# A change to a kernel

A Trainium2 kernel in Tile. Each change is traced through the code before it is run; then its result is given, and at the end why.

## The reference

~~~python
import jax, jax.numpy as jnp
from jax import lax
import numpy as np
D_MODEL = 2048
BATCH = 1
SEQ = 256
DEPTH = 1
N_MIXERS = 2
EXPAND = 2
BRANCH_WIDTH = EXPAND * D_MODEL
SC_WIDTH = 3
LRU_CONV_WIDTH = 4
LRU_HEAD_DIM = 256
LRU_HEADS = BRANCH_WIDTH // LRU_HEAD_DIM
RGLRU_C = 8.0
N_CONV_LAYERS = (DEPTH + 1) // N_MIXERS
N_LRU_LAYERS = DEPTH // N_MIXERS
EPS = 1e-6
kernel_name = "hybrid_shortconv_rglru_adaln"
def rmsnorm(x, g):
    xf = x.astype(jnp.float32)
    y = xf * lax.rsqrt(jnp.mean(xf * xf, axis=-1, keepdims=True) + EPS)
    return (y * g.astype(jnp.float32)).astype(x.dtype)
def adaln(h, c, w, b):
    mod = jnp.einsum('bd,df->bf', jax.nn.silu(c), w) + b
    shift, scale, gate = jnp.split(mod, 3, axis=-1)
    h = h * (1.0 + scale[:, None, :]) + shift[:, None, :]
    return h, gate
def causal_depthwise_conv(u, w):
    width, e = w.shape
    rhs = w[:, None, :].astype(u.dtype)
    return lax.conv_general_dilated(
        u, rhs, window_strides=(1,), padding=[(width - 1, 0)],
        dimension_numbers=('NWC', 'WIO', 'NWC'), feature_group_count=e)
def short_conv_mixer(h, w_in, conv_w, w_out):
    proj = jnp.einsum('bsd,de->bse', h, w_in)
    b_gate, c_gate, v, g = jnp.split(proj, 4, axis=-1)
    u = causal_depthwise_conv(c_gate * v, conv_w)
    y = b_gate * u * jax.nn.silu(g)
    return jnp.einsum('bse,ed->bsd', y, w_out)
def _linear_recurrence_combine(left, right):
    a_l, b_l = left
    a_r, b_r = right
    return a_l * a_r, a_r * b_l + b_r
def rglru_mixer(h, w_in, conv_w, conv_b, w_a, b_a, w_x, b_x, lam, w_out):
    proj = jnp.einsum('bsd,de->bse', h, w_in)
    v, g = jnp.split(proj, 2, axis=-1)
    v = causal_depthwise_conv(v, conv_w) + conv_b
    bsz, seq, e = v.shape
    n_heads, head_dim = w_a.shape[0], w_a.shape[1]
    vh = v.reshape(bsz, seq, n_heads, head_dim)
    r = jax.nn.sigmoid(jnp.einsum('bshi,hij->bshj', vh, w_a) + b_a).reshape(bsz, seq, e)
    i = jax.nn.sigmoid(jnp.einsum('bshi,hij->bshj', vh, w_x) + b_x).reshape(bsz, seq, e)
    log_a = -RGLRU_C * r.astype(jnp.float32) * jax.nn.softplus(-lam.astype(jnp.float32))
    a = jnp.exp(log_a)
    norm_mult = jnp.sqrt(-jnp.expm1(2.0 * log_a))
    b = norm_mult * (i * v).astype(jnp.float32)
    _, hs = lax.associative_scan(_linear_recurrence_combine, (a, b), axis=1)
    y = hs.astype(h.dtype) * jax.nn.silu(g)
    return jnp.einsum('bse,ed->bsd', y, w_out)
def setup_inputs(seed: int = 0) -> dict:
    key = jax.random.key(seed)
    ks = jax.random.split(key, 24)
    D, E, H, Dh = D_MODEL, BRANCH_WIDTH, LRU_HEADS, LRU_HEAD_DIM
    nA, nB = N_CONV_LAYERS, N_LRU_LAYERS
    f32 = jnp.float32
    n = lambda k, shape, s: jax.random.normal(k, shape, f32) * s
    x = jax.random.normal(ks[0], (BATCH, SEQ, D), f32)
    c = jax.random.normal(ks[1], (BATCH, D), f32)
    norm_g = 1.0 + n(ks[2], (DEPTH, D), 0.02)
    ada_w = n(ks[3], (DEPTH, D, 3 * D), 0.5 * D ** -0.5)
    ada_b = n(ks[4], (DEPTH, 3 * D), 0.02)
    sc_w_in = n(ks[5], (nA, D, 4 * E), D ** -0.5)
    sc_conv_w = n(ks[6], (nA, SC_WIDTH, E), SC_WIDTH ** -0.5)
    sc_w_out = n(ks[7], (nA, E, D), E ** -0.5)
    lru_w_in = n(ks[8], (nB, D, 2 * E), D ** -0.5)
    lru_conv_w = n(ks[9], (nB, LRU_CONV_WIDTH, E), LRU_CONV_WIDTH ** -0.5)
    lru_conv_b = n(ks[10], (nB, E), 0.02)
    lru_w_a = n(ks[11], (nB, H, Dh, Dh), Dh ** -0.5)
    lru_b_a = n(ks[12], (nB, H, Dh), 0.02)
    lru_w_x = n(ks[13], (nB, H, Dh, Dh), Dh ** -0.5)
    lru_b_x = n(ks[14], (nB, H, Dh), 0.02)
    a_pow_c = jax.random.uniform(ks[15], (nB, E), f32, minval=0.9, maxval=0.999)
    a0 = a_pow_c ** (1.0 / RGLRU_C)
    lru_lambda = jnp.log(a0) - jnp.log1p(-a0)
    lru_w_out = n(ks[16], (nB, E, D), E ** -0.5)
    final_g = 1.0 + n(ks[17], (D,), 0.02)
    return {
        "x": x, "c": c, "norm_g": norm_g, "ada_w": ada_w, "ada_b": ada_b,
        "sc_w_in": sc_w_in, "sc_conv_w": sc_conv_w, "sc_w_out": sc_w_out,
        "lru_w_in": lru_w_in, "lru_conv_w": lru_conv_w, "lru_conv_b": lru_conv_b,
        "lru_w_a": lru_w_a, "lru_b_a": lru_b_a, "lru_w_x": lru_w_x, "lru_b_x": lru_b_x,
        "lru_lambda": lru_lambda, "lru_w_out": lru_w_out, "final_g": final_g,
    }
def reference(x, c, norm_g, ada_w, ada_b, sc_w_in, sc_conv_w, sc_w_out,
              lru_w_in, lru_conv_w, lru_conv_b, lru_w_a, lru_b_a, lru_w_x, lru_b_x,
              lru_lambda, lru_w_out, final_g):
    for layer in range(DEPTH):
        j = layer // N_MIXERS
        h = rmsnorm(x, norm_g[layer])
        h, gate = adaln(h, c, ada_w[layer], ada_b[layer])
        if layer % N_MIXERS == 0:
            y = short_conv_mixer(h, sc_w_in[j], sc_conv_w[j], sc_w_out[j])
        else:
            y = rglru_mixer(h, lru_w_in[j], lru_conv_w[j], lru_conv_b[j],
                            lru_w_a[j], lru_b_a[j], lru_w_x[j], lru_b_x[j],
                            lru_lambda[j], lru_w_out[j])
        x = x + gate[:, None, :] * y
    return rmsnorm(x, final_g)
_drawn_inputs = setup_inputs
def setup_inputs(seed=0):
    import zlib
    import numpy as np
    out = dict(_drawn_inputs(seed))
    spreads = {}
    factors = {'norm_g': 5.944, 'ada_b': 2.767, 'final_g': 2.829}
    for name, (base, spread) in spreads.items():
        noise = np.random.default_rng([zlib.crc32(name.encode()), seed]).standard_normal(out[name].shape)
        drawn = base * np.exp(spread * noise) if base else spread * noise
        out[name] = __import__('jax').numpy.asarray(drawn.astype(out[name].dtype))
    for name, factor in factors.items():
        out[name] = (out[name] * factor).astype(out[name].dtype)
    return out
~~~

## The kernel

This version passes the check below.

~~~python
from contextlib import ExitStack
import concourse.bass as bass
import concourse.tile as tile
from concourse import mybir
from concourse._compat import with_exitstack
from concourse.masks import make_identity
F32 = mybir.dt.float32
F32R = mybir.dt.float32r
AF = mybir.ActivationFunctionType
ALU = mybir.AluOpType
P = 128
D = 2048
E = 4096
T = 256
KT = D // P
NCT = E // P
TT = T // P
EPS = 1e-6
NS = 12
HALF = 6
GROUPS = [2, 2, 3, 4, 5]
SLOT = 2048
@with_exitstack
def short_conv_layer(ctx: ExitStack, tc: tile.TileContext, x, c, norm_g, ada_w, ada_b, w_in, conv_w, w_out, final_g, out):
    nc = tc.nc
    PSUM = bass.MemoryType.PSUM
    const = ctx.enter_context(tc.tile_pool(name="const", bufs=1))
    wpool = ctx.enter_context(tc.tile_pool(name="wpool", bufs=3))
    psum = ctx.enter_context(tc.tile_pool(name="psum", bufs=6, space=PSUM))
    hpool = ctx.enter_context(tc.tile_pool(name="hpool", bufs=1, side="right"))
    rows1 = const.tile([80, P], F32, tag="rows1", name="rows1")
    rows2 = const.tile([96, P], F32, tag="rows2", name="rows2")
    nc.sync.dma_start(rows1[0:16, :], c.rearrange("o (k p) -> (o k) p", p=P))
    nc.sync.dma_start(rows1[16:32, :], norm_g.rearrange("o (k p) -> (o k) p", p=P))
    nc.sync.dma_start(rows1[32:80, :], ada_b.rearrange("o (k p) -> (o k) p", p=P))
    nc.sync.dma_start(rows2[:, :], conv_w.rearrange("w (k p) -> (w k) p", p=P))
    xt = []
    for t in range(TT):
        xx = wpool.tile([P, SLOT], F32, tag="raw", name=f"x{t}", bufs=5)
        nc.sync.dma_start(xx, x[t * P : (t + 1) * P, :])
        xt.append(xx)
    ident = const.tile([P, P], F32, tag="ident", name="ident")
    make_identity(nc, ident)
    ones = const.tile([P, P], F32, tag="ones", name="ones")
    nc.vector.memset(ones, 1.0)
    eps_t = const.tile([P, 1], F32, tag="eps", name="eps_t")
    nc.vector.memset(eps_t, EPS)
    ssq = const.tile([P, TT], F32, tag="ssq", name="ssq")
    rstd = const.tile([P, TT], F32, tag="rstd", name="rstd")
    for t in range(TT):
        junk = wpool.tile([P, SLOT], F32, tag="raw", name=f"junk{t}", bufs=5)
        nc.scalar.activation(junk, xt[t], AF.Square, accum_out=ssq[:, t : t + 1])
    nc.scalar.activation(rstd, ssq, AF.Sqrt, bias=eps_t, scale=1.0 / D)
    nc.vector.reciprocal(rstd, rstd)
    for t in range(TT):
        nc.vector.tensor_scalar_mul(xt[t], xt[t], rstd[:, t : t + 1])
    vec = const.tile([P, 80], F32, tag="vec", name="vec")
    cw = const.tile([P, 96], F32, tag="cw", name="cw")
    for rows, n, dst in ((rows1, 80, vec), (rows2, 96, cw)):
        tp = psum.tile([P, 512], F32, tag="sm", name="tp_v", bufs=2)
        nc.tensor.transpose(tp[:, :n], rows[:n, :], ident[:n, :n])
        nc.vector.tensor_copy(dst, tp[:, :n])
    sc_ = const.tile([P, KT], F32, tag="silu", name="silu_c")
    nc.scalar.activation(sc_, vec[:, 0:16], AF.Silu)
    gT = vec[:, 16:32]
    b_shift = vec[:, 32:48]
    b_scale = vec[:, 48:64]
    shift = const.tile([P, KT], F32, tag="shift", name="shift")
    scale = const.tile([P, KT], F32, tag="scale", name="scale")
    hT = hpool.tile([P, KT, 2 * T], F32R, tag="big", name="hT")
    n_split = [0]
    def split(raw, n, pool_share=0):
        hi = wpool.tile([P, SLOT], F32R, tag="hi", name="hi")
        lo = wpool.tile([P, SLOT], F32R, tag="lo", name="lo")
        n_split[0] += 1
        eng = nc.gpsimd if pool_share and n_split[0] % pool_share == 0 else nc.vector
        nc.scalar.copy(hi[:, :n], raw[:, :n])
        eng.tensor_tensor(out=lo[:, :n], in0=raw[:, :n], in1=hi[:, :n].bitcast(F32), op=ALU.subtract)
        return hi, lo
    def mm_in(dst, wh, wl, k, first, last, whole_first):
        hh = hT[:, k, 0:T]
        hl = hT[:, k, T : 2 * T]
        nc.tensor.matmul(dst, wh, hh, start=first and whole_first, stop=False, skip_group_check=True)
        nc.tensor.matmul(dst, wh, hl, start=False, stop=False, skip_group_check=True)
        nc.tensor.matmul(dst, wl, hh, start=False, stop=last, skip_group_check=True)
    def conv(ct, u, cv):
        nc.scalar.activation(u, cv, AF.Copy, scale=cw[:, 64 + ct : 65 + ct])
        nc.vector.scalar_tensor_tensor(
            out=u[:, 1:T], in0=cv[:, 0 : T - 1], scalar=cw[:, 32 + ct : 33 + ct], in1=u[:, 1:T], op0=ALU.mult, op1=ALU.add
        )
        nc.vector.scalar_tensor_tensor(
            out=u[:, 2:T], in0=cv[:, 0 : T - 2], scalar=cw[:, ct : ct + 1], in1=u[:, 2:T], op0=ALU.mult, op1=ALU.add
        )
    accp = tc.alloc_tile_pool(name="accp", bufs=1, side="right")
    acc = accp.tile([P, 4, NS, T], F32, tag="acc", name="acc")
    adap = tc.alloc_tile_pool(name="adap", bufs=2)
    k0 = 0
    for g, nk in enumerate(GROUPS):
        w = nk * P
        kk = {2: 8, 3: 4, 4: 4, 5: 2}[nk]
        gv = adap.tile([P, 2, 5 * P], F32, tag="gv", name="gv")
        for part in range(2):
            col = part * D + k0 * P
            for j in range(0, KT, kk):
                at = adap.tile([P, SLOT], F32, tag="at", name="at", bufs=3)
                at3 = at[:, : kk * w].rearrange("p (k f) -> p k f", k=kk)
                nc.sync.dma_start(at3, ada_w[0, j * P : (j + kk) * P, col : col + w].rearrange("(k p) f -> p k f", p=P))
                for i in range(kk):
                    s = sc_[:, j + i : j + i + 1]
                    if j + i == 0:
                        nc.vector.tensor_scalar_mul(gv[:, part, :w], at3[:, i, :], s)
                    else:
                        nc.vector.scalar_tensor_tensor(
                            out=gv[:, part, :w], in0=at3[:, i, :], scalar=s, in1=gv[:, part, :w], op0=ALU.mult, op1=ALU.add
                        )
        ps = psum.tile([P, 512], F32, tag="sm", name="ps_g", bufs=2)
        for part in range(2):
            for i in range(nk):
                j = part * nk + i
                nc.tensor.matmul(ps[:, j : j + 1], gv[:, part, i * P : (i + 1) * P], ones[:, 0:1], start=True, stop=True)
        ks = slice(k0, k0 + nk)
        nc.vector.tensor_tensor(out=shift[:, ks], in0=ps[:, 0:nk], in1=b_shift[:, ks], op=ALU.add)
        nc.vector.tensor_tensor(out=scale[:, ks], in0=ps[:, nk : 2 * nk], in1=b_scale[:, ks], op=ALU.add)
        nc.vector.scalar_tensor_tensor(
            out=scale[:, ks], in0=scale[:, ks], scalar=1.0, in1=gT[:, ks], op0=ALU.add, op1=ALU.mult
        )
        for k in range(k0, k0 + nk):
            tp = psum.tile([P, 512], F32, tag="sm", name="tp_h", bufs=2)
            for t in range(TT):
                nc.tensor.transpose(tp[:, t * P : (t + 1) * P], xt[t][:, k * P : (k + 1) * P], ident)
            hf = const.tile([P, T], F32, tag="hf", name="hf", bufs=2)
            nc.vector.tensor_scalar(
                out=hf, in0=tp[:, :T], scalar1=scale[:, k : k + 1], scalar2=shift[:, k : k + 1], op0=ALU.mult, op1=ALU.add
            )
            nc.scalar.copy(hT[:, k, 0:T], hf)
            nc.vector.tensor_tensor(out=hT[:, k, T : 2 * T], in0=hf, in1=hT[:, k, 0:T].bitcast(F32), op=ALU.subtract)
        for half in range(NS // HALF):
            for q in (1, 2, 3, 0):
                col = q * E + half * HALF * P
                banks = [psum.tile([P, 512], F32, tag="mm", name="mm_s") for _ in range(HALF // 2)]
                for s0 in range(0, nk, 2):
                    sk = min(2, nk - s0)
                    n = sk * HALF * P
                    raw = wpool.tile([P, SLOT], F32, tag="raw", name="raw", bufs=5)
                    r = (k0 + s0) * P
                    nc.sync.dma_start(
                        raw[:, :n].rearrange("p (k f) -> p k f", k=sk),
                        w_in[0, r : r + sk * P, col : col + HALF * P].rearrange("(k p) f -> p k f", p=P),
                    )
                    hi, lo = split(raw, n, 3)
                    for i in range(sk):
                        for m in range(HALF):
                            o = (i * HALF + m) * P
                            dst = banks[m // 2][:, (m % 2) * T : (m % 2 + 1) * T]
                            mm_in(dst, hi[:, o : o + P], lo[:, o : o + P], k0 + s0 + i, s0 + i == 0, s0 + i == nk - 1, m % 2 == 0)
                for b in range(HALF // 2):
                    a = acc[:, q, half * HALF + 2 * b : half * HALF + 2 * b + 2, :].rearrange("p a t -> p (a t)")
                    if g == 0:
                        nc.scalar.copy(a, banks[b])
                    else:
                        nc.vector.tensor_tensor(out=a, in0=banks[b], in1=a, op=ALU.add)
        k0 += nk
    adap.release()
    ysp = ctx.enter_context(tc.tile_pool(name="ysp", bufs=1))
    ys = ysp.tile([P, NS, 2, T], F32R, tag="ys", name="ys")
    for ct in range(0, NS, 2):
        cq, vq, gq, bq = (acc[:, q, ct : ct + 2, :] for q in (1, 2, 3, 0))
        nc.gpsimd.tensor_tensor(out=cq, in0=cq, in1=vq, op=ALU.mult)
        nc.scalar.activation(gq, gq, AF.Silu)
        for j in range(2):
            conv(ct + j, vq[:, j, :], cq[:, j, :])
        nc.gpsimd.tensor_tensor(out=gq, in0=gq, in1=bq, op=ALU.mult)
        nc.vector.tensor_tensor(out=vq, in0=vq, in1=gq, op=ALU.mult)
        nc.scalar.copy(ys[:, ct : ct + 2, 0, :], vq)
        nc.vector.tensor_tensor(
            out=ys[:, ct : ct + 2, 1, :], in0=vq, in1=ys[:, ct : ct + 2, 0, :].bitcast(F32), op=ALU.subtract
        )
    accp.release()
    yrp = ctx.enter_context(tc.tile_pool(name="yrp", bufs=1, side="right"))
    tmp = ctx.enter_context(tc.tile_pool(name="tmp", bufs=1))
    yr = yrp.tile([P, NCT - NS, 2, T], F32R, tag="yr", name="yr")
    gate = yrp.tile([P, D], F32, tag="gate", name="gate")
    nc.sync.dma_start(gate, ada_b[0:1, 2 * D : 3 * D].partition_broadcast(P))
    gate_todo = [(dc, j) for dc in range(4) for j in range(0, KT, 4)]
    gacc = [None]
    def gate_piece():
        if not gate_todo:
            return
        dc, j = gate_todo.pop(0)
        at = wpool.tile([P, SLOT], F32, tag="raw", name="at_g", bufs=5)
        at3 = at.rearrange("p (k f) -> p k f", k=4)
        col = 2 * D + dc * 512
        nc.sync.dma_start(at3, ada_w[0, j * P : (j + 4) * P, col : col + 512].rearrange("(k p) f -> p k f", p=P))
        if j == 0:
            gacc[0] = tmp.tile([P, 512], F32, tag="gacc", name="gacc")
        ga = gacc[0]
        for i in range(4):
            s = sc_[:, j + i : j + i + 1]
            if j + i == 0:
                nc.vector.tensor_scalar_mul(ga, at3[:, i, :], s)
            else:
                nc.vector.scalar_tensor_tensor(out=ga, in0=at3[:, i, :], scalar=s, in1=ga, op0=ALU.mult, op1=ALU.add)
        if j + 4 == KT:
            ps = psum.tile([P, 512], F32, tag="sm", name="ps_gate", bufs=2)
            nc.tensor.matmul(ps, ones, ga, start=True, stop=True)
            gd = gate[:, dc * 512 : (dc + 1) * 512]
            nc.vector.tensor_tensor(out=gd, in0=ps, in1=gd, op=ALU.add)
    KP = 8
    n_piece = 0
    for ct in range(NS, NCT, 2):
        got = {}
        for q in (1, 2, 3, 0):
            bank = psum.tile([P, 512], F32, tag="mm", name="mm_b")
            col = q * E + ct * P
            for kp in range(0, KT, KP):
                raw = wpool.tile([P, SLOT], F32, tag="raw", name="raw", bufs=5)
                nc.sync.dma_start(
                    raw.rearrange("p (k f) -> p k f", k=KP),
                    w_in[0, kp * P : (kp + KP) * P, col : col + 2 * P].rearrange("(k p) f -> p k f", p=P),
                )
                hi, lo = split(raw, SLOT)
                for m in range(2):
                    for i in range(KP):
                        o = (i * 2 + m) * P
                        mm_in(bank[:, m * T : (m + 1) * T], hi[:, o : o + P], lo[:, o : o + P], kp + i, kp + i == 0, kp + i == KT - 1, m == 0)
                n_piece += 1
                if n_piece % 4 == 2:
                    gate_piece()
            if q == 1:
                cv = tmp.tile([P, 2 * T], F32, tag="cv", name="cv", bufs=2)
                nc.scalar.copy(cv, bank)
            elif q == 2:
                nc.vector.tensor_tensor(out=cv, in0=bank, in1=cv, op=ALU.mult)
                u = tmp.tile([P, 2, T], F32, tag="u", name="u")
                for j in range(2):
                    conv(ct + j, u[:, j, :], cv[:, j * T : (j + 1) * T])
            elif q == 3:
                sg = tmp.tile([P, 2, T], F32, tag="sg", name="sg")
                nc.scalar.activation(sg, bank.rearrange("p (a t) -> p a t", a=2), AF.Silu)
                nc.gpsimd.tensor_tensor(out=u, in0=u, in1=sg, op=ALU.mult)
            else:
                y0 = ct - NS
                nc.vector.tensor_tensor(out=u, in0=bank.rearrange("p (a t) -> p a t", a=2), in1=u, op=ALU.mult)
                nc.scalar.copy(yr[:, y0 : y0 + 2, 0, :], u)
                nc.vector.tensor_tensor(
                    out=yr[:, y0 : y0 + 2, 1, :], in0=u, in1=yr[:, y0 : y0 + 2, 0, :].bitcast(F32), op=ALU.subtract
                )
    while gate_todo:
        gate_piece()
    big = hpool.tile([P, 4, D], F32, tag="big", name="big")
    fg = big[:, 2, :]
    for t in range(TT):
        nc.sync.dma_start(big[:, t, :], x[t * P : (t + 1) * P, :])
    nc.sync.dma_start(fg, final_g.rearrange("(o d) -> o d", o=1).partition_broadcast(P))
    fsq = const.tile([P, TT, 4], F32, tag="fsq", name="fsq")
    EP = 4
    for dc in range(4):
        dcs = slice(dc * 512, (dc + 1) * 512)
        po = [psum.tile([P, 512], F32, tag="mm", name="mm_o") for _ in range(TT)]
        for ep in range(0, NCT, EP):
            raw = wpool.tile([P, SLOT], F32, tag="raw", name="raw", bufs=5)
            nc.sync.dma_start(
                raw.rearrange("p (k f) -> p k f", k=EP),
                w_out[0, ep * P : (ep + EP) * P, dcs].rearrange("(k p) f -> p k f", p=P),
            )
            hi, lo = split(raw, SLOT)
            for t in range(TT):
                for i in range(EP):
                    ct = ep + i
                    y = ys[:, ct] if ct < NS else yr[:, ct - NS]
                    yh = y[:, 0, t * P : (t + 1) * P]
                    yl = y[:, 1, t * P : (t + 1) * P]
                    o = slice(i * 512, (i + 1) * 512)
                    nc.tensor.matmul(po[t], yh, hi[:, o], start=ct == 0, stop=False)
                    nc.tensor.matmul(po[t], yh, lo[:, o], start=False, stop=False)
                    nc.tensor.matmul(po[t], yl, hi[:, o], start=False, stop=ct == NCT - 1)
        for t in range(TT):
            r = big[:, t, dcs]
            pr = big[:, 3, (dc % 2) * 1024 + t * 512 : (dc % 2) * 1024 + (t + 1) * 512]
            nc.vector.tensor_tensor(out=pr, in0=po[t], in1=gate[:, dcs], op=ALU.mult)
            nc.vector.tensor_tensor(out=r, in0=r, in1=pr, op=ALU.add)
            nc.scalar.activation(pr, r, AF.Square, accum_out=fsq[:, t, dc : dc + 1])
    for t in range(TT):
        fs = const.tile([P, 1], F32, tag="fs", name="fs", bufs=2)
        nc.vector.reduce_sum(fs, fsq[:, t, :], axis=mybir.AxisListType.X)
        nc.scalar.activation(fs, fs, AF.Sqrt, bias=eps_t, scale=1.0 / D)
        nc.vector.reciprocal(fs, fs)
        for dh in range(2):
            dd = slice(dh * 1024, (dh + 1) * 1024)
            nc.vector.scalar_tensor_tensor(
                out=big[:, t, dd], in0=big[:, t, dd], scalar=fs, in1=fg[:, dd], op0=ALU.mult, op1=ALU.mult
            )
            nc.sync.dma_start(out[t * P : (t + 1) * P, dd], big[:, t, dd])
_INS = ["x", "c", "norm_g", "ada_w", "ada_b", "sc_w_in", "sc_conv_w", "sc_w_out", "final_g"]
def kernel(**inputs):
    import numpy as _np
    import concourse.bacc as _bacc
    from concourse.bass_utils import run_bass_kernel_spmd as _run
    nc = _bacc.Bacc("TRN2", target_bir_lowering=False, num_devices=1)
    arrays, args = {}, []
    for name in _INS:
        a = _np.ascontiguousarray(inputs[name])
        if name in ("x", "sc_conv_w"):
            a = a.reshape(a.shape[1:])
        arrays[f"in_{name}_dram"] = a
        args.append(nc.dram_tensor(f"in_{name}_dram", a.shape, mybir.dt.from_np(a.dtype), kind="ExternalInput").ap())
    args.append(nc.dram_tensor("out_0_dram", (T, D), F32, kind="ExternalOutput").ap())
    with tile.TileContext(nc) as tc:
        short_conv_layer(tc, *args)
    r = _run(nc, [arrays], core_ids=[0])
    return r.results[0]["out_0_dram"].reshape(1, T, D)
~~~

## The check

Each version is built for the chip and then run in the instruction-level simulator with its race detector on. The run must end, and the outputs must be finite and agree with the reference within bounds. A version can fail by a data race, a semaphore race, a deadlock, NaN or inf, wrong values, a read of memory that it has not written, or a refusal by the build. The simulator fills memory that was never written with NaN and refuses most reads of bytes that still belong to an earlier tile. Tile gives a tile its slot at its first write; tiles of one tag take their slots in the order in which the code first writes them, while other ready work may be reordered; a deadlock over slots is found when the kernel is built. The race detector takes semaphore waits and drains, with what follows from them, as order. Queue order serves between TensorE's matmuls and transposes, except in the row-tile case below; on another engine it does not order a compute instruction's write after an earlier compute instruction's read, whatever the distance. It also counts as data races, when nothing orders them, two engines on one PSUM bank and 32-partition quadrant, reads included; two matmuls from different row tiles of one tiling mode into one bank and quadrant; and two Pool instructions in which different Q7 cores both read or both write the same 16 partitions, the cores being counted from each operand's start partition. A wait on an engine's compute instruction covers its earlier compute instructions. Most reads of SBUF or PSUM bytes last written under another tensor's name are refused, padding included.

## Change 1, to the kernel above

~~~diff
--- before.py
+++ after.py
@@ -16,10 +16,39 @@
 NCT = E // P
 TT = T // P
 EPS = 1e-6
-NS = 12
-HALF = 6
-GROUPS = [2, 2, 3, 4, 5]
+CHUNKS = [6, 5, 5]
+NS = sum(CHUNKS)
+ADA = [1, 1, 2, 2, 2, 2, 2, 2, 2]
 SLOT = 2048
+ASLOT = 1024
+QUARTERS = (1, 2, 3, 0)
+def plan():
+    rate = 0.34e6
+    steps, done, ready = [], {}, []
+    load, pe, group = 8.0, 0.0, 0
+    parts = [(ch, q) for ch in range(len(CHUNKS)) for q in QUARTERS]
+    def ada():
+        nonlocal load, group
+        steps.append(("ada", group))
+        load += ADA[group] * 2 * D * P * 4 / rate + 0.3
+        ready.extend([load + 4.0] * ADA[group])
+        group += 1
+    ada()
+    while any(done.get(p, 0) < KT for p in parts):
+        for p in parts:
+            lo = done.get(p, 0)
+            if lo == KT:
+                continue
+            while group < len(ADA) and (len(ready) <= lo or load + ADA[group] * 2 * D * P * 4 / rate < pe - 4.0):
+                ada()
+            pe = max(pe, ready[lo])
+            hi = sum(r <= pe for r in ready)
+            n = (hi - lo) * CHUNKS[p[0]]
+            steps.append(("mm", *p, lo, hi))
+            done[p] = hi
+            load += n * P * P * 4 / rate
+            pe = max(pe, load + 3.0 - n * 0.2) + n * 0.328
+    return steps
 @with_exitstack
 def short_conv_layer(ctx: ExitStack, tc: tile.TileContext, x, c, norm_g, ada_w, ada_b, w_in, conv_w, w_out, final_g, out):
     nc = tc.nc
@@ -28,61 +57,76 @@
     wpool = ctx.enter_context(tc.tile_pool(name="wpool", bufs=3))
     psum = ctx.enter_context(tc.tile_pool(name="psum", bufs=6, space=PSUM))
     hpool = ctx.enter_context(tc.tile_pool(name="hpool", bufs=1, side="right"))
+    def raw_tile(name):
+        return wpool.tile([P, SLOT], F32, tag="raw", name=name, bufs=3)
     rows1 = const.tile([80, P], F32, tag="rows1", name="rows1")
     rows2 = const.tile([96, P], F32, tag="rows2", name="rows2")
     nc.sync.dma_start(rows1[0:16, :], c.rearrange("o (k p) -> (o k) p", p=P))
+    xt = [raw_tile(f"x{t}") for t in range(TT)]
+    for t in range(TT):
+        for dh in range(2):
+            dd = slice(dh * (D // 2), (dh + 1) * (D // 2))
+            nc.sync.dma_start(xt[t][:, dd], x[t * P : (t + 1) * P, dd])
     nc.sync.dma_start(rows1[16:32, :], norm_g.rearrange("o (k p) -> (o k) p", p=P))
     nc.sync.dma_start(rows1[32:80, :], ada_b.rearrange("o (k p) -> (o k) p", p=P))
-    nc.sync.dma_start(rows2[:, :], conv_w.rearrange("w (k p) -> (w k) p", p=P))
-    xt = []
-    for t in range(TT):
-        xx = wpool.tile([P, SLOT], F32, tag="raw", name=f"x{t}", bufs=5)
-        nc.sync.dma_start(xx, x[t * P : (t + 1) * P, :])
-        xt.append(xx)
     ident = const.tile([P, P], F32, tag="ident", name="ident")
     make_identity(nc, ident)
     ones = const.tile([P, P], F32, tag="ones", name="ones")
     nc.vector.memset(ones, 1.0)
     eps_t = const.tile([P, 1], F32, tag="eps", name="eps_t")
     nc.vector.memset(eps_t, EPS)
-    ssq = const.tile([P, TT], F32, tag="ssq", name="ssq")
+    ssq = const.tile([P, 2, TT], F32, tag="ssq", name="ssq")
     rstd = const.tile([P, TT], F32, tag="rstd", name="rstd")
+    junk = wpool.tile([P, SLOT], F32, tag="hi", name="junk")
     for t in range(TT):
-        junk = wpool.tile([P, SLOT], F32, tag="raw", name=f"junk{t}", bufs=5)
-        nc.scalar.activation(junk, xt[t], AF.Square, accum_out=ssq[:, t : t + 1])
-    nc.scalar.activation(rstd, ssq, AF.Sqrt, bias=eps_t, scale=1.0 / D)
+        for dh in range(2):
+            dd = slice(dh * (D // 2), (dh + 1) * (D // 2))
+            nc.scalar.activation(junk[:, dd], xt[t][:, dd], AF.Square, accum_out=ssq[:, dh, t : t + 1])
+    nc.vector.tensor_tensor(out=rstd, in0=ssq[:, 0, :], in1=ssq[:, 1, :], op=ALU.add)
+    nc.scalar.activation(rstd, rstd, AF.Sqrt, bias=eps_t, scale=1.0 / D)
     nc.vector.reciprocal(rstd, rstd)
-    for t in range(TT):
-        nc.vector.tensor_scalar_mul(xt[t], xt[t], rstd[:, t : t + 1])
+    for dh in range(2):
+        dd = slice(dh * (D // 2), (dh + 1) * (D // 2))
+        for t in range(TT):
+            nc.vector.tensor_scalar_mul(xt[t][:, dd], xt[t][:, dd], rstd[:, t : t + 1])
+    hT = hpool.tile([P, KT, 2 * T], F32R, tag="big", name="hT")
+    hh_ = hT[:, :, 0:T]
+    hl_ = hT[:, :, T : 2 * T]
+    x0 = const.tile([P, T], F32, tag="x0", name="x0")
     vec = const.tile([P, 80], F32, tag="vec", name="vec")
     cw = const.tile([P, 96], F32, tag="cw", name="cw")
-    for rows, n, dst in ((rows1, 80, vec), (rows2, 96, cw)):
+    silu_c = const.tile([P, KT], F32, tag="silu", name="silu_c")
+    def turn(rows, n, lo, dst):
         tp = psum.tile([P, 512], F32, tag="sm", name="tp_v", bufs=2)
-        nc.tensor.transpose(tp[:, :n], rows[:n, :], ident[:n, :n])
-        nc.vector.tensor_copy(dst, tp[:, :n])
-    sc_ = const.tile([P, KT], F32, tag="silu", name="silu_c")
-    nc.scalar.activation(sc_, vec[:, 0:16], AF.Silu)
+        nc.tensor.transpose(tp[:, : n - lo], rows[lo:n, :], ident[lo:n, lo:n])
+        nc.vector.tensor_copy(dst, tp[:, : n - lo])
+    turn(rows1, 16, 0, vec[:, 0:16])
+    nc.scalar.activation(silu_c, vec[:, 0:16], AF.Silu)
+    for k in range(0, KT, 2):
+        tp = psum.tile([P, 2, T], F32, tag="sm", name="tp_x", bufs=2)
+        for i in range(2):
+            for t in range(TT):
+                nc.tensor.transpose(tp[:, i, t * P : (t + 1) * P], xt[t][:, (k + i) * P : (k + i + 1) * P], ident)
+        if k == 0:
+            nc.scalar.copy(x0, tp[:, 0, :])
+        nc.scalar.copy(hh_[:, k : k + 2, :], tp)
+        nc.vector.tensor_tensor(
+            out=hl_[:, k : k + 2, :], in0=tp, in1=hh_[:, k : k + 2, :].bitcast(F32), op=ALU.subtract
+        )
+    turn(rows1, 80, 0, vec)
     gT = vec[:, 16:32]
     b_shift = vec[:, 32:48]
     b_scale = vec[:, 48:64]
+    nc.sync.dma_start(rows2[:, :], conv_w.rearrange("w (k p) -> (w k) p", p=P))
+    turn(rows2, 96, 0, cw)
     shift = const.tile([P, KT], F32, tag="shift", name="shift")
     scale = const.tile([P, KT], F32, tag="scale", name="scale")
-    hT = hpool.tile([P, KT, 2 * T], F32R, tag="big", name="hT")
-    n_split = [0]
-    def split(raw, n, pool_share=0):
+    def split(raw, n):
         hi = wpool.tile([P, SLOT], F32R, tag="hi", name="hi")
         lo = wpool.tile([P, SLOT], F32R, tag="lo", name="lo")
-        n_split[0] += 1
-        eng = nc.gpsimd if pool_share and n_split[0] % pool_share == 0 else nc.vector
         nc.scalar.copy(hi[:, :n], raw[:, :n])
-        eng.tensor_tensor(out=lo[:, :n], in0=raw[:, :n], in1=hi[:, :n].bitcast(F32), op=ALU.subtract)
+        nc.vector.tensor_tensor(out=lo[:, :n], in0=raw[:, :n], in1=hi[:, :n].bitcast(F32), op=ALU.subtract)
         return hi, lo
-    def mm_in(dst, wh, wl, k, first, last, whole_first):
-        hh = hT[:, k, 0:T]
-        hl = hT[:, k, T : 2 * T]
-        nc.tensor.matmul(dst, wh, hh, start=first and whole_first, stop=False, skip_group_check=True)
-        nc.tensor.matmul(dst, wh, hl, start=False, stop=False, skip_group_check=True)
-        nc.tensor.matmul(dst, wl, hh, start=False, stop=last, skip_group_check=True)
     def conv(ct, u, cv):
         nc.scalar.activation(u, cv, AF.Copy, scale=cw[:, 64 + ct : 65 + ct])
         nc.vector.scalar_tensor_tensor(
@@ -91,90 +135,107 @@
         nc.vector.scalar_tensor_tensor(
             out=u[:, 2:T], in0=cv[:, 0 : T - 2], scalar=cw[:, ct : ct + 1], in1=u[:, 2:T], op0=ALU.mult, op1=ALU.add
         )
+    def split_y(dst, y):
+        nc.scalar.copy(dst[:, :, 0, :], y)
+        nc.vector.tensor_tensor(out=dst[:, :, 1, :], in0=y, in1=dst[:, :, 0, :].bitcast(F32), op=ALU.subtract)
     accp = tc.alloc_tile_pool(name="accp", bufs=1, side="right")
     acc = accp.tile([P, 4, NS, T], F32, tag="acc", name="acc")
     adap = tc.alloc_tile_pool(name="adap", bufs=2)
-    k0 = 0
-    for g, nk in enumerate(GROUPS):
+    adas = ada_w[0].rearrange("(k p) (s f) -> p k s f", p=P, s=3)
+    def ada_group(k0, nk):
         w = nk * P
-        kk = {2: 8, 3: 4, 4: 4, 5: 2}[nk]
-        gv = adap.tile([P, 2, 5 * P], F32, tag="gv", name="gv")
-        for part in range(2):
-            col = part * D + k0 * P
-            for j in range(0, KT, kk):
-                at = adap.tile([P, SLOT], F32, tag="at", name="at", bufs=3)
-                at3 = at[:, : kk * w].rearrange("p (k f) -> p k f", k=kk)
-                nc.sync.dma_start(at3, ada_w[0, j * P : (j + kk) * P, col : col + w].rearrange("(k p) f -> p k f", p=P))
-                for i in range(kk):
-                    s = sc_[:, j + i : j + i + 1]
-                    if j + i == 0:
-                        nc.vector.tensor_scalar_mul(gv[:, part, :w], at3[:, i, :], s)
-                    else:
-                        nc.vector.scalar_tensor_tensor(
-                            out=gv[:, part, :w], in0=at3[:, i, :], scalar=s, in1=gv[:, part, :w], op0=ALU.mult, op1=ALU.add
-                        )
+        kk = ASLOT // (2 * w)
+        gv = adap.tile([P, 2, 2 * P], F32, tag="gv", name="gv")
+        g2 = gv[:, :, :w]
+        for j in range(0, KT, kk):
+            at = adap.tile([P, ASLOT], F32, tag="at", name="at", bufs=4)
+            at4 = at.rearrange("p (k s f) -> p k s f", k=kk, s=2)
+            for s in range(2):
+                nc.sync.dma_start(at4[:, :, s, :], adas[:, j : j + kk, s, k0 * P : k0 * P + w])
+            for i in range(kk):
+                s = silu_c[:, j + i : j + i + 1]
+                if j + i == 0:
+                    nc.vector.tensor_scalar_mul(g2, at4[:, i], s)
+                else:
+                    nc.vector.scalar_tensor_tensor(out=g2, in0=at4[:, i], scalar=s, in1=g2, op0=ALU.mult, op1=ALU.add)
         ps = psum.tile([P, 512], F32, tag="sm", name="ps_g", bufs=2)
-        for part in range(2):
+        for s in range(2):
             for i in range(nk):
-                j = part * nk + i
-                nc.tensor.matmul(ps[:, j : j + 1], gv[:, part, i * P : (i + 1) * P], ones[:, 0:1], start=True, stop=True)
+                j = s * nk + i
+                nc.tensor.matmul(ps[:, j : j + 1], gv[:, s, i * P : (i + 1) * P], ones[:, 0:1], start=True, stop=True)
         ks = slice(k0, k0 + nk)
+        nc.vector.tensor_tensor(out=scale[:, ks], in0=ps[:, nk : 2 * nk], in1=b_scale[:, ks], op=ALU.add)
         nc.vector.tensor_tensor(out=shift[:, ks], in0=ps[:, 0:nk], in1=b_shift[:, ks], op=ALU.add)
-        nc.vector.tensor_tensor(out=scale[:, ks], in0=ps[:, nk : 2 * nk], in1=b_scale[:, ks], op=ALU.add)
         nc.vector.scalar_tensor_tensor(
             out=scale[:, ks], in0=scale[:, ks], scalar=1.0, in1=gT[:, ks], op0=ALU.add, op1=ALU.mult
         )
         for k in range(k0, k0 + nk):
-            tp = psum.tile([P, 512], F32, tag="sm", name="tp_h", bufs=2)
-            for t in range(TT):
-                nc.tensor.transpose(tp[:, t * P : (t + 1) * P], xt[t][:, k * P : (k + 1) * P], ident)
-            hf = const.tile([P, T], F32, tag="hf", name="hf", bufs=2)
-            nc.vector.tensor_scalar(
-                out=hf, in0=tp[:, :T], scalar1=scale[:, k : k + 1], scalar2=shift[:, k : k + 1], op0=ALU.mult, op1=ALU.add
+            if k == 0:
+                hf = x0
+            else:
+                hf = const.tile([P, T], F32, tag="hf", name="hf", bufs=2)
+                nc.vector.tensor_tensor(out=hf, in0=hh_[:, k].bitcast(F32), in1=hl_[:, k].bitcast(F32), op=ALU.add)
+            nc.scalar.activation(hf, hf, AF.Identity, bias=shift[:, k : k + 1], scale=scale[:, k : k + 1])
+            nc.scalar.copy(hh_[:, k], hf)
+            nc.vector.tensor_tensor(out=hl_[:, k], in0=hf, in1=hh_[:, k].bitcast(F32), op=ALU.subtract)
+    def part(ch, q, k0, k1):
+        n_ct = CHUNKS[ch]
+        ct0 = sum(CHUNKS[:ch])
+        col = q * E + ct0 * P
+        nb = (n_ct + 1) // 2
+        banks = [psum.tile([P, 512], F32, tag="mm", name="mm_s") for _ in range(nb)]
+        step = SLOT // (n_ct * P)
+        for s0 in range(k0, k1, step):
+            sk = min(step, k1 - s0)
+            n = sk * n_ct * P
+            raw = raw_tile("raw_s")
+            nc.sync.dma_start(
+                raw[:, :n].rearrange("p (k f) -> p k f", k=sk),
+                w_in[0, s0 * P : (s0 + sk) * P, col : col + n_ct * P].rearrange("(k p) f -> p k f", p=P),
             )
-            nc.scalar.copy(hT[:, k, 0:T], hf)
-            nc.vector.tensor_tensor(out=hT[:, k, T : 2 * T], in0=hf, in1=hT[:, k, 0:T].bitcast(F32), op=ALU.subtract)
-        for half in range(NS // HALF):
-            for q in (1, 2, 3, 0):
-                col = q * E + half * HALF * P
-                banks = [psum.tile([P, 512], F32, tag="mm", name="mm_s") for _ in range(HALF // 2)]
-                for s0 in range(0, nk, 2):
-                    sk = min(2, nk - s0)
-                    n = sk * HALF * P
-                    raw = wpool.tile([P, SLOT], F32, tag="raw", name="raw", bufs=5)
-                    r = (k0 + s0) * P
-                    nc.sync.dma_start(
-                        raw[:, :n].rearrange("p (k f) -> p k f", k=sk),
-                        w_in[0, r : r + sk * P, col : col + HALF * P].rearrange("(k p) f -> p k f", p=P),
-                    )
-                    hi, lo = split(raw, n, 3)
-                    for i in range(sk):
-                        for m in range(HALF):
-                            o = (i * HALF + m) * P
-                            dst = banks[m // 2][:, (m % 2) * T : (m % 2 + 1) * T]
-                            mm_in(dst, hi[:, o : o + P], lo[:, o : o + P], k0 + s0 + i, s0 + i == 0, s0 + i == nk - 1, m % 2 == 0)
-                for b in range(HALF // 2):
-                    a = acc[:, q, half * HALF + 2 * b : half * HALF + 2 * b + 2, :].rearrange("p a t -> p (a t)")
-                    if g == 0:
-                        nc.scalar.copy(a, banks[b])
-                    else:
-                        nc.vector.tensor_tensor(out=a, in0=banks[b], in1=a, op=ALU.add)
-        k0 += nk
-    adap.release()
-    ysp = ctx.enter_context(tc.tile_pool(name="ysp", bufs=1))
-    ys = ysp.tile([P, NS, 2, T], F32R, tag="ys", name="ys")
-    for ct in range(0, NS, 2):
-        cq, vq, gq, bq = (acc[:, q, ct : ct + 2, :] for q in (1, 2, 3, 0))
-        nc.gpsimd.tensor_tensor(out=cq, in0=cq, in1=vq, op=ALU.mult)
+            hi, lo = split(raw, n)
+            for i in range(sk):
+                k = s0 + i
+                hh, hl = hh_[:, k], hl_[:, k]
+                for m in range(n_ct):
+                    o = slice((i * n_ct + m) * P, (i * n_ct + m + 1) * P)
+                    dst = banks[m // 2][:, (m % 2) * T : (m % 2 + 1) * T]
+                    nc.tensor.matmul(dst, hi[:, o], hh, start=k == k0 and m % 2 == 0, stop=False, skip_group_check=True)
+                    nc.tensor.matmul(dst, hi[:, o], hl, start=False, stop=False, skip_group_check=True)
+                    nc.tensor.matmul(dst, lo[:, o], hh, start=False, stop=k == k1 - 1, skip_group_check=True)
+        for b in range(nb):
+            nm = min(2, n_ct - 2 * b)
+            a = acc[:, q, ct0 + 2 * b : ct0 + 2 * b + nm, :].rearrange("p a t -> p (a t)")
+            if k0 == 0:
+                nc.scalar.copy(a, banks[b][:, : nm * T])
+            else:
+                nc.vector.tensor_tensor(out=a, in0=banks[b][:, : nm * T], in1=a, op=ALU.add)
+    def mixed(ct, n):
+        cq, vq, gq, bq = (acc[:, q, ct : ct + n, :] for q in QUARTERS)
+        nc.vector.tensor_tensor(out=cq, in0=cq, in1=vq, op=ALU.mult)
         nc.scalar.activation(gq, gq, AF.Silu)
-        for j in range(2):
+        for j in range(n):
             conv(ct + j, vq[:, j, :], cq[:, j, :])
-        nc.gpsimd.tensor_tensor(out=gq, in0=gq, in1=bq, op=ALU.mult)
+        nc.vector.tensor_tensor(out=gq, in0=gq, in1=bq, op=ALU.mult)
         nc.vector.tensor_tensor(out=vq, in0=vq, in1=gq, op=ALU.mult)
-        nc.scalar.copy(ys[:, ct : ct + 2, 0, :], vq)
-        nc.vector.tensor_tensor(
-            out=ys[:, ct : ct + 2, 1, :], in0=vq, in1=ys[:, ct : ct + 2, 0, :].bitcast(F32), op=ALU.subtract
-        )
+        split_y(ys[:, ct : ct + n], vq)
+    groups_left = len(ADA)
+    ys = None
+    for step in plan():
+        if step[0] == "ada":
+            g = step[1]
+            ada_group(sum(ADA[:g]), ADA[g])
+            if g == len(ADA) - 1:
+                adap.release()
+                ysp = ctx.enter_context(tc.tile_pool(name="ysp", bufs=1))
+                ys = ysp.tile([P, NS, 2, T], F32R, tag="ys", name="ys")
+        else:
+            _, ch, q, k0, k1 = step
+            part(ch, q, k0, k1)
+            if q == QUARTERS[-1] and k1 == KT:
+                ct0 = sum(CHUNKS[:ch])
+                for ct in range(0, CHUNKS[ch], 2):
+                    mixed(ct0 + ct, min(2, CHUNKS[ch] - ct))
     accp.release()
     yrp = ctx.enter_context(tc.tile_pool(name="yrp", bufs=1, side="right"))
     tmp = ctx.enter_context(tc.tile_pool(name="tmp", bufs=1))
@@ -187,15 +248,14 @@
         if not gate_todo:
             return
         dc, j = gate_todo.pop(0)
-        at = wpool.tile([P, SLOT], F32, tag="raw", name="at_g", bufs=5)
+        at = raw_tile("at_g")
         at3 = at.rearrange("p (k f) -> p k f", k=4)
-        col = 2 * D + dc * 512
-        nc.sync.dma_start(at3, ada_w[0, j * P : (j + 4) * P, col : col + 512].rearrange("(k p) f -> p k f", p=P))
+        nc.sync.dma_start(at3, adas[:, j : j + 4, 2, dc * 512 : (dc + 1) * 512])
         if j == 0:
             gacc[0] = tmp.tile([P, 512], F32, tag="gacc", name="gacc")
         ga = gacc[0]
         for i in range(4):
-            s = sc_[:, j + i : j + i + 1]
+            s = silu_c[:, j + i : j + i + 1]
             if j + i == 0:
                 nc.vector.tensor_scalar_mul(ga, at3[:, i, :], s)
             else:
@@ -208,12 +268,11 @@
     KP = 8
     n_piece = 0
     for ct in range(NS, NCT, 2):
-        got = {}
-        for q in (1, 2, 3, 0):
-            bank = psum.tile([P, 512], F32, tag="mm", name="mm_b")
+        for q in QUARTERS:
+            banks = [psum.tile([P, 2, T], F32, tag="mm", name="mm_b") for _ in range(2)]
             col = q * E + ct * P
             for kp in range(0, KT, KP):
-                raw = wpool.tile([P, SLOT], F32, tag="raw", name="raw", bufs=5)
+                raw = raw_tile("raw")
                 nc.sync.dma_start(
                     raw.rearrange("p (k f) -> p k f", k=KP),
                     w_in[0, kp * P : (kp + KP) * P, col : col + 2 * P].rearrange("(k p) f -> p k f", p=P),
@@ -221,30 +280,32 @@
                 hi, lo = split(raw, SLOT)
                 for m in range(2):
                     for i in range(KP):
-                        o = (i * 2 + m) * P
-                        mm_in(bank[:, m * T : (m + 1) * T], hi[:, o : o + P], lo[:, o : o + P], kp + i, kp + i == 0, kp + i == KT - 1, m == 0)
+                        k = kp + i
+                        o = slice((i * 2 + m) * P, (i * 2 + m + 1) * P)
+                        nc.tensor.matmul(
+                            banks[m].rearrange("p a t -> p (a t)"), hi[:, o], hT[:, k, :], start=k == 0, stop=False, skip_group_check=True
+                        )
+                        nc.tensor.matmul(banks[m][:, 0, :], lo[:, o], hh_[:, k], start=False, stop=k == KT - 1, skip_group_check=True)
                 n_piece += 1
                 if n_piece % 4 == 2:
                     gate_piece()
+            z = tmp.tile([P, 2, T], F32, tag=f"z{q}", name=f"z{q}", bufs=1)
+            for m in range(2):
+                nc.scalar.copy(z[:, m, :], banks[m][:, 1, :])
+                nc.vector.tensor_tensor(out=z[:, m, :], in0=banks[m][:, 0, :], in1=z[:, m, :], op=ALU.add)
             if q == 1:
-                cv = tmp.tile([P, 2 * T], F32, tag="cv", name="cv", bufs=2)
-                nc.scalar.copy(cv, bank)
+                zc = z
             elif q == 2:
-                nc.vector.tensor_tensor(out=cv, in0=bank, in1=cv, op=ALU.mult)
-                u = tmp.tile([P, 2, T], F32, tag="u", name="u")
+                nc.vector.tensor_tensor(out=zc, in0=z, in1=zc, op=ALU.mult)
                 for j in range(2):
-                    conv(ct + j, u[:, j, :], cv[:, j * T : (j + 1) * T])
+                    conv(ct + j, z[:, j, :], zc[:, j, :])
+                u = z
             elif q == 3:
-                sg = tmp.tile([P, 2, T], F32, tag="sg", name="sg")
-                nc.scalar.activation(sg, bank.rearrange("p (a t) -> p a t", a=2), AF.Silu)
-                nc.gpsimd.tensor_tensor(out=u, in0=u, in1=sg, op=ALU.mult)
-            else:
-                y0 = ct - NS
-                nc.vector.tensor_tensor(out=u, in0=bank.rearrange("p (a t) -> p a t", a=2), in1=u, op=ALU.mult)
-                nc.scalar.copy(yr[:, y0 : y0 + 2, 0, :], u)
-                nc.vector.tensor_tensor(
-                    out=yr[:, y0 : y0 + 2, 1, :], in0=u, in1=yr[:, y0 : y0 + 2, 0, :].bitcast(F32), op=ALU.subtract
-                )
+                nc.scalar.activation(z, z, AF.Silu)
+                nc.vector.tensor_tensor(out=u, in0=u, in1=z, op=ALU.mult)
+            else:
+                nc.vector.tensor_tensor(out=u, in0=z, in1=u, op=ALU.mult)
+                split_y(yr[:, ct - NS : ct - NS + 2], u)
     while gate_todo:
         gate_piece()
     big = hpool.tile([P, 4, D], F32, tag="big", name="big")
@@ -254,43 +315,60 @@
     nc.sync.dma_start(fg, final_g.rearrange("(o d) -> o d", o=1).partition_broadcast(P))
     fsq = const.tile([P, TT, 4], F32, tag="fsq", name="fsq")
     EP = 4
-    for dc in range(4):
-        dcs = slice(dc * 512, (dc + 1) * 512)
-        po = [psum.tile([P, 512], F32, tag="mm", name="mm_o") for _ in range(TT)]
-        for ep in range(0, NCT, EP):
-            raw = wpool.tile([P, SLOT], F32, tag="raw", name="raw", bufs=5)
-            nc.sync.dma_start(
-                raw.rearrange("p (k f) -> p k f", k=EP),
-                w_out[0, ep * P : (ep + EP) * P, dcs].rearrange("(k p) f -> p k f", p=P),
-            )
-            hi, lo = split(raw, SLOT)
-            for t in range(TT):
-                for i in range(EP):
-                    ct = ep + i
-                    y = ys[:, ct] if ct < NS else yr[:, ct - NS]
-                    yh = y[:, 0, t * P : (t + 1) * P]
-                    yl = y[:, 1, t * P : (t + 1) * P]
-                    o = slice(i * 512, (i + 1) * 512)
-                    nc.tensor.matmul(po[t], yh, hi[:, o], start=ct == 0, stop=False)
-                    nc.tensor.matmul(po[t], yh, lo[:, o], start=False, stop=False)
-                    nc.tensor.matmul(po[t], yl, hi[:, o], start=False, stop=ct == NCT - 1)
-        for t in range(TT):
-            r = big[:, t, dcs]
-            pr = big[:, 3, (dc % 2) * 1024 + t * 512 : (dc % 2) * 1024 + (t + 1) * 512]
-            nc.vector.tensor_tensor(out=pr, in0=po[t], in1=gate[:, dcs], op=ALU.mult)
-            nc.vector.tensor_tensor(out=r, in0=r, in1=pr, op=ALU.add)
-            nc.scalar.activation(pr, r, AF.Square, accum_out=fsq[:, t, dc : dc + 1])
-    for t in range(TT):
+    LATE = 3
+    def out_mm(po, t, ep, hi, lo):
+        for i in range(EP):
+            ct = ep * EP + i
+            y = ys[:, ct] if ct < NS else yr[:, ct - NS]
+            yh = y[:, 0, t * P : (t + 1) * P]
+            yl = y[:, 1, t * P : (t + 1) * P]
+            o = slice(i * 512, (i + 1) * 512)
+            nc.tensor.matmul(po, yh, hi[:, o], start=ct == 0, stop=False)
+            nc.tensor.matmul(po, yh, lo[:, o], start=False, stop=False)
+            nc.tensor.matmul(po, yl, hi[:, o], start=False, stop=ct == NCT - 1)
+    def finish(t):
         fs = const.tile([P, 1], F32, tag="fs", name="fs", bufs=2)
         nc.vector.reduce_sum(fs, fsq[:, t, :], axis=mybir.AxisListType.X)
         nc.scalar.activation(fs, fs, AF.Sqrt, bias=eps_t, scale=1.0 / D)
         nc.vector.reciprocal(fs, fs)
         for dh in range(2):
             dd = slice(dh * 1024, (dh + 1) * 1024)
-            nc.vector.scalar_tensor_tensor(
-                out=big[:, t, dd], in0=big[:, t, dd], scalar=fs, in1=fg[:, dd], op0=ALU.mult, op1=ALU.mult
+            if dh == 0:
+                nc.scalar.activation(big[:, t, dd], big[:, t, dd], AF.Copy, scale=fs)
+            else:
+                nc.vector.tensor_scalar_mul(big[:, t, dd], big[:, t, dd], fs)
+            nc.sync.dma_start(out[t * P : (t + 1) * P, dd], big[:, t, dd])
+    for dc in range(4):
+        dcs = slice(dc * 512, (dc + 1) * 512)
+        po = [psum.tile([P, 512], F32, tag="mm", name="mm_o") for _ in range(TT)]
+        n_ep = NCT // EP
+        late = []
+        for ep in range(n_ep):
+            raw = raw_tile("raw_o")
+            nc.sync.dma_start(
+                raw.rearrange("p (k f) -> p k f", k=EP),
+                w_out[0, ep * EP * P : (ep + 1) * EP * P, dcs].rearrange("(k p) f -> p k f", p=P),
             )
-            nc.sync.dma_start(out[t * P : (t + 1) * P, dd], big[:, t, dd])
+            hi, lo = split(raw, SLOT)
+            out_mm(po[0], 0, ep, hi, lo)
+            if dc == 3 and ep >= n_ep - LATE:
+                late.append((ep, hi, lo))
+            else:
+                out_mm(po[1], 1, ep, hi, lo)
+        def gated(t):
+            r = big[:, t, dcs]
+            pr = big[:, 3, (dc % 2) * 1024 + t * 512 : (dc % 2) * 1024 + (t + 1) * 512]
+            nc.vector.tensor_tensor(out=pr, in0=po[t], in1=gate[:, dcs], op=ALU.mult)
+            nc.vector.tensor_tensor(out=r, in0=r, in1=pr, op=ALU.add)
+            nc.scalar.activation(pr, r, AF.Square, accum_out=fsq[:, t, dc : dc + 1])
+            nc.vector.tensor_tensor(out=r, in0=r, in1=fg[:, dcs], op=ALU.mult)
+        gated(0)
+        if dc == 3:
+            finish(0)
+        for ep, hi, lo in late:
+            out_mm(po[1], 1, ep, hi, lo)
+        gated(1)
+    finish(1)
 _INS = ["x", "c", "norm_g", "ada_w", "ada_b", "sc_w_in", "sc_conv_w", "sc_w_out", "final_g"]
 def kernel(**inputs):
     import numpy as _np
~~~

### Trace

1. Hunks in order.
 - Constants: NS = 6+5+5 = 16, `ADA` sums to 1+1+7·2 = 16, and `plan()` produces the step list.
 - Front: `raw` goes from 5 to 3 slots, x is loaded in halves, `junk` takes a `hi` slot, and `ssq` becomes [P,2,2].
 - Front, continued: all x transposes move ahead of the ada groups into `hT`, `x0` is new, and `turn` runs three times.
 - `ada_group`: `at` is 4×1024 floats with shift and scale side by side, and h is rebuilt from `hh_`+`hl_`.
 - `part`/`mixed`: chunked k ranges go through tag `mm` (6 banks) into `acc`; Pool work moves to VectorE.
 - Second phase: two banks per quarter, 512-wide matmuls, and tags `z0`..`z3`.
 - Output: the `late` matmuls, with `fg` multiplied inside `gated`.

2. Space. wpool is 9·8192 = 73728, hT 32768 and acc 4·16·1024 = 65536.
 - const: rows and matrices 2048, x0 1024, hf 2048, vec and cw 704, three 64-byte vectors 192, and small tiles rounded to 32 bytes about 192. That is 6208.
 - With adap (at 4·4096 + gv 2·2048 = 20480) the total is 198720. With ys instead (16·2048 = 32768) it is 211008.
 - About 208 KiB is available, about 212,800 bytes, so about 1,800 remain. The earlier kernel summed to about 212032 at its own peak (5 raw, 34816 of adap), which is larger.
 - After `accp.release()`: 6208 + 73728 + 32768 + hT 32768 + yr 32768 + gate 8192 + tmp 10240 = 196672. Space closes.

3. Does `plan()` index a missing entry or stall? First call: `ada()` gives `ready` one entry. For (0,1), lo=0, `pe=max(pe, ready[0])`, so hi ≥ 1. Since `pe ≥ ready[lo]` and `ready` rises, hi > lo on every trip. If `len(ready) <= lo` with lo < 16, groups remain, because the ADA sum is 16. Every hi counts only entries of groups already put into `steps`, so `part` never precedes the `ada_group` that writes its k.

4. Is `ys` None when `mixed` runs? `k1 == KT` needs 16 entries in `ready`, hence group 8 was already emitted, and that branch creates `ys`. adap is the top of the left side when it is released, so ysp takes its place; Tile orders the first `ys` write after the last gv and at readers.

5. Front values. The sum of the two `ssq` halves feeds Sqrt with scale 1/D, which is the mean square over 2048. `xt` is scaled by halves before the transposes. `turn(rows1, 16, 0, ...)` reads only rows 0..15, written by the c DMA. The later `turn(rows1, 80, 0, vec)` rewrites columns 0..15 with the same numbers after the Silu read; Tile tracks that write-after-read. `gT` and the bias slices are read only after it in program order.

6. Does `junk` in tag `hi` cause trouble? It is 8192 bytes, like `hi`, is first in the tag's order and is never read. Its halves are rewritten by the same ScalarE queue, which the Trainium skill's ScalarE/PSUM material calls strict FIFO; as completion order that is weaker, but Tile's access history also sees the write-after-write on one tile.

7. Transposes: `tp` [P,2,T] is 512 floats, one bank. ScalarE copies x0 (k=0) and then hh from it; VectorE reads both the bank and hh, so its wait on the hh copy also covers the x0 copy. The two readers never overlap in one bank.

8. Rebuilding h. For k=0, `hf = x0`, exact. For k ≥ 1, hh+hl restores x to the precision of the pair of float32r halves. The Identity activation computes scale·x + shift, with scale already (1+scale)·g. Then hh is overwritten: VectorE read hh to make hf, and the ScalarE copy depends on hf, so the order holds. hl is rewritten after that copy by its own read of hh. Precision stays near what the split matmuls keep anyway.

9. ada shapes. w=128 gives kk=4, w=256 gives kk=2; kk·2·w = 1024 both times. `adas[:, j:j+kk, s, ...]` is [128,kk,w], equal to `at4[:, :, s, :]`; s=0 is shift, 1 scale and 2 gate, as in the reference's split. The inner reassignment of `s` comes after the DMA loop. ps columns 0..nk−1 are shift and nk..2nk−1 scale. Each start clears bits, not data, so columns finished earlier survive.

10. `part`. n_ct=6: step 2, n ≤ 1536. n_ct=5: step 3, n ≤ 1920; both fit 2048. nb=3. At k=k0, m even starts and clears the bank, then m odd finds clear bits and overwrites. This is the idiom the Trainium skill's PSUM page gives for groups sharing a bank on disjoint columns. For n_ct=5 the last bank has only columns 0..255 written, and `nm=1` reads only those. The k0=0 copy initialises every acc slice before any add. Two parts use 6 banks, and sm adds 2, for 8 in all.

11. `mixed` with n=1 for the fifth column tile: ct0+4, `ys[:, ct:ct+1]`, and `cw` indexed by the global ct. conv overwrites vq only after cq = cq·vq read it.

12. Second phase. The k=0 matmul starts over the full 512 columns: hi·hh on the left, hi·hl on the right. lo·hh adds to the left only. Is a stop missing on the right half? Its last matmul has `stop=False`; the group check is skipped, and last_mm does nothing on the chip by the PSUM page, so a synchronised read gets the sum. Then ScalarE copies the right half to z, and VectorE adds the left half using z, which orders the two engines in that bank. A builder check on an unstopped group is not visible here.

13. z lifetimes. z1 holds c, then c·v. conv writes u over z2 after z2 was consumed; z3 is Silu(g), z0 is b. Each tag has one slot, and the next ct's first writes wait for reads earlier in program order, so no cycle forms. The 64 pieces trigger 16 gate pieces, all 16 of the list.

14. Does `late` deadlock over three hi/lo slots? At dc=3, eps 5, 6 and 7 are held. Their slots come from eps 2, 3 and 4, fully used by both `out_mm` calls. No split follows, so nothing waits on the held tiles. po[0] and po[1] are separate banks; po[1] gets start at ct 0 and stop at ct 31. gate_piece and raw use 3 raw slots, each freed by its split or products.

15. Ending. The Square reads r before `r *= fg`, a tracked write-after-read, so fsq is over the ungained value. `finish` multiplies by 1/rms, giving r·g/rms. fsq's four columns for t=0 are written before `finish(0)`, and likewise for t=1.

16. Weighing. No fault was followed to a failure. The riskiest new access is the read of `banks[m][:, 1, :]`, whose group never receives a stop; `skip_group_check=True` and the z dependence close it as far as the lines show. Next is the ys peak, about 1,800 bytes inside the limit. The forecast is a pass.

Verdict before the run: it passes the check (chance of passing: 80 in 100).

### Result

The version gave wrong values.

~~~text
output 0 (1, 256, 2048): relative error 2.215e-01 (under 2e-2 is asked for); farthest at (0, 144, 1279): -4.355027198791504 for -14.756002426147461
~~~

## Trying a fix

The message reports relative error 2.215e-01 against 2e-2. `if q == QUARTERS[-1] and k1 == KT:` takes quarter 0 as the last to finish, but `plan()` may call `ada()` between two quarters of one pass. With `ready` at 14, pass five takes (0,1) and (0,2) only to k=14; at (0,3), `load` plus the next group is about 246.7, below `pe - 4.0` of about 250.5, so group 8 is emitted and (0,3), (0,0) reach 16. `mixed` then consumes chunk 0 with c and v lacking k=14 and 15; the sixth pass adds them too late. Six of 32 column tiles lose an eighth of both factors: roughly sqrt(6/32·(1-(7/8)²)) = 0.21. `mixed` must await all four quarters; counting completions at the call keeps the planned interleaving.

~~~diff
--- before.py
+++ after.py
@@ -220,5 +220,5 @@
         nc.vector.tensor_tensor(out=vq, in0=vq, in1=gq, op=ALU.mult)
         split_y(ys[:, ct : ct + n], vq)
-    groups_left = len(ADA)
+    quarters_done = [0] * len(CHUNKS)
     ys = None
     for step in plan():
@@ -233,5 +233,7 @@
             _, ch, q, k0, k1 = step
             part(ch, q, k0, k1)
-            if q == QUARTERS[-1] and k1 == KT:
+            if k1 == KT:
+                quarters_done[ch] += 1
+            if k1 == KT and quarters_done[ch] == len(QUARTERS):
                 ct0 = sum(CHUNKS[:ch])
                 for ct in range(0, CHUNKS[ch], 2):
~~~

Each chunk and quarter emits `k1 == KT` once, so the fourth count triggers `mixed` exactly once, after every add into its `acc` slices. Chunk 0 now mixes after (0,2) in the sixth pass, before `accp.release()` and with `ys` already made. No tile or byte is added. The estimated error accounts for the reported size, which leaves little room for a second hidden fault; the right-half sums in the second phase remain the main doubt. Chance of passing: 93 in 100.

The patched version passed the check.

The run confirms that the count of finished quarters cures the fault and shows no second one behind it; the patched version was not run on a chip. In program order chunk 0 is now mixed after the sixth sweep's (0,2), behind chunks 1 and 2. Another place to mend is `plan()`, where one `hi` for all four quarters of a chunk would keep them level.

## Why change 1 failed

The rule comes from the code: `mixed` may run for a chunk only when all four of its quarters in `acc` hold all 16 k. Before the change every quarter took the same `nk` in each group, and mixing followed the whole loop, so no such test was needed. The order is in the program itself, so a chip would compute the same wrong values (not run).

The trace in hindsight. Step 4 is true as written but stopped short. It stated "`k1 == KT` needs 16 entries in `ready`" and asked only whether `ys` exists. It did not ask whether quarter 0 finishing means that quarters 1, 2 and 3 have finished, and step 11 then checked only the indices and order inside `mixed`. Step 3 noted that hi exceeds lo but worked out only the first trip of `plan()`.

The constants are all printed, and one sweep is enough to raise the question: in the first, (2,1) stops at 1 while (2,2) reaches 2. Even without the arithmetic, `hi = sum(r <= pe for r in ready)` is recomputed for each part with a growing `pe` and a `ready` that may grow, so equal progress is not guaranteed.

To carry over. When a change replaces a fixed loop nest with a computed schedule, run that schedule to its last sweeps and check that at each consumer's trigger every accumulator it reads is complete, not just the one listed last; the trigger may test this or the schedule may guarantee it.
